# A change to a kernel

A Trainium2 kernel in Tile. Each change is traced through the code before it is run; then its result is given, and at the end why.

## The inputs

From the reference program:

~~~python
D_MODEL = 1024
BATCH = 1
SEQ = 1024
DEPTH = 2
GRID_W = 64
CTX_LEN = 256
EPS = 1e-6
GLA_HEADS = 4
GLA_DK = 32
GLA_DV = 64
GLA_K = GLA_HEADS * GLA_DK
GLA_V = GLA_HEADS * GLA_DV
GATE_RANK = 16
GATE_TEMP = 16.0
GLA_CHUNK = 64
DIFF_HEADS = 4
DIFF_DH = 64
DIFF_DV = 2 * DIFF_DH
DIFF_QK = DIFF_HEADS * 2 * DIFF_DH
DIFF_V = DIFF_HEADS * DIFF_DV
Q_BLOCK = 128
ROPE_BASE = 10000.0
AX_DIM = DIFF_DH // 2
POOL_WINDOWS = (2, 4, 8, 16)
POOL_CH = 64
POOL_W = len(POOL_WINDOWS) * POOL_CH
MIX_WIDTH = GLA_V + DIFF_V + POOL_W
IN_SIZES = (GLA_K, GLA_K, GLA_V, GLA_V, GATE_RANK, GATE_RANK, DIFF_QK, DIFF_QK, DIFF_V, POOL_W)
IN_COLS = GLA_K + GLA_K + GLA_V + GLA_V + GATE_RANK + GATE_RANK + DIFF_QK + DIFF_QK + DIFF_V + POOL_W
N_GROUPS = 4
EXPERTS_PER_GROUP = 4
N_EXPERTS = N_GROUPS * EXPERTS_PER_GROUP
TOP_K = 2
D_EXPERT = 512
MOE_BLOCK = 256
kernel_name = "hybrid_gla_diffattn_pool_hmoe_dit"
~~~

The reference program's inputs, by name, type and shape:

~~~text
x: float32 [1, 1024, 1024]
c: float32 [1, 1024]
ctx: float32 [1, 256, 1024]
c_ctx: float32 [1024]
w_mod: float32 [2, 1024, 6144]
b_mod: float32 [2, 6144]
norm1: float32 [2, 1024]
norm2: float32 [2, 1024]
w_in: float32 [2, 1024, 2592]
w_out: float32 [2, 1024, 1024]
gla_wa2_f: float32 [2, 16, 128]
gla_ba_f: float32 [2, 128]
gla_wa2_b: float32 [2, 16, 128]
gla_ba_b: float32 [2, 128]
gla_norm: float32 [2, 256]
lam_q1: float32 [2, 64]
lam_k1: float32 [2, 64]
lam_q2: float32 [2, 64]
lam_k2: float32 [2, 64]
diff_norm: float32 [2, 512]
pool_w: float32 [2, 4, 64, 64]
pool_scale: float32 [2, 256]
router_wg: float32 [2, 1024, 4]
router_bg: float32 [2, 4]
router_we: float32 [2, 1024, 16]
router_be: float32 [2, 16]
exp_w1: float32 [2, 16, 1024, 512]
exp_w3: float32 [2, 16, 1024, 512]
exp_w2: float32 [2, 16, 512, 1024]
final_norm: float32 [1024]
~~~

## The kernel

This version passes the check below. Parts that the changes do not touch are left out, as marked.

~~~python
import math
from contextlib import ExitStack
import concourse.bass as bass
import concourse.tile as tile
from concourse import mybir
from concourse._compat import with_exitstack
F32 = mybir.dt.float32
F32R = mybir.dt.float32r
BF16 = mybir.dt.bfloat16
I32 = mybir.dt.int32
AF = mybir.ActivationFunctionType
OP = mybir.AluOpType
# ... lines 13 to 15 left out
P = 128
D = 1024
KD = D // P
NCTX = 256
NLAT = 1024
NTOK = NCTX + NLAT
CT = NCTX // P
NTILE = NTOK // P
DEPTH = 2
# ... lines 25 to 27 left out
NG, EPG = 4, 4
NE = NG * EPG
DE = 512
NUNIT = 12
POOL_WINDOWS = (2, 4, 8, 16)
VGA = 304
N_TG = 14
G_QG, G_KG, G_OG, G_PL, G_KD, G_QD = 0, 1, 2, 4, 6, 10
# ... lines 36 to 41 stand in the diff
    return [(0, NCTX, 1), (NCTX, 512, 0), (NCTX + 512, 512, 0)]
@with_exitstack
def backbone_kernel(ctx: ExitStack, tc: tile.TileContext, x, ctx_in, cond, w_mod, b_mod, norm1, norm2, w_in_t, w_in_vg,
                    w_in_vd, w_out, wa2, gla_norm, lam_v, diff_norm, pool_w, pool_scale, router_w, router_b,
                    experts, final_norm, consts, rope, slot0, levels, edges, out, dbg=None, depth=DEPTH):
    nc = tc.nc
    dbg = dbg or {}
    def split(hi, lo, src):
        nc.scalar.activation(out=hi, in_=src, func=AF.Copy)
# ... lines 51 to 55 left out
    def rsqrt_seed(y, v):
        nc.vector.tensor_scalar(out=y.bitcast(I32), in0=v.bitcast(I32), scalar1=1, scalar2=None,
                                op0=OP.logical_shift_right)
        nc.vector.tensor_scalar(out=y.bitcast(I32), in0=y.bitcast(I32), scalar1=-1.0, scalar2=MAGIC,
                                op0=OP.mult, op1=OP.add)
    def rsqrt_step(y, t, v):
# ... lines 62 to 74 stand in the diff
    nc.sync.dma_start(out=cs, in_=consts)
    ident = cs[:, C_ID:C_ID + P]
    mask_d = [cs[:, C_MF:C_MF + P], cs[:, C_MB:C_MB + P]]
    u_d = [cs[:, C_UF:C_UF + 130], cs[:, C_UB:C_UB + 130]]
    blk1 = cs[:, C_BO:C_BO + 2]
    e16 = cs[:, C_E16:C_E16 + 16]
# ... lines 81 to 90 left out
    modd = dram.tile([DEPTH, 2, 6 * D], F32, name="modd")
# ... lines 92 to 107 left out
    NB = 3
    for l in range(depth):
# ... lines 110 to 112 left out
        tiles = list(range(t0, NTILE))
        cap = NTOK if not last else NLAT
        ns = NE * cap
        lst = ctx.enter_context(ExitStack())
        lp = lst.enter_context(tc.tile_pool(name=f"lp{l}", bufs=1))
        slots = dram.tile([ns, 3], F32, name=f"slots{l}")
        nc.scalar.dma_start(out=slots, in_=slot0[0:ns, :])
        cnt_i = lp.tile([P, NE], I32, name="cnt_i")
        ix = lp.tile([P, NB * NE], I32, name="ix")
        sw = lp.tile([P, NB * NE], F32, name="sw")
        yx = lp.tile([P, NB * NE], I32, name="yx")
# ... lines 124 to 127 left out
        di = lp.tile([P, NTILE, 2], I32, name="di")
# ... lines 129 to 139 left out
        with ExitStack() as st:
# ... lines 141 to 145 left out
            def load_raw(src, n):
                parts = 1 if n == P else 2
                raws = []
                for j in range(parts):
# ... lines 150 to 153 left out
                    raws.append(rv)
# ... lines 155 to 173 left out
            with ExitStack() as st1:
                sp = st1.enter_context(tc.tile_pool(name=f"s1{l}", bufs=2, reuse_waits="tile"))
# ... lines 176 to 180 left out
                def mod_round(lm, r):
# ... lines 182 to 185 left out
                    for k in range(KD):
# ... lines 187 to 193 left out
                        yield
# ... lines 195 to 200 left out
                    for g in range(4):
                        nc.scalar.dma_start(out=modd[lm, :, r * 2048 + g * 512:r * 2048 + (g + 1) * 512],
# ... lines 203 to 219 left out
                    yield
# ... lines 221 to 229 left out
                def front(ci):
                    ss = sp.tile([P, 2], F32, name="ss", tag="ss")
                    zf[ci] = hp.tile([P, 2, D], F32, name="zf", tag=f"hl{ci}", bufs=1)
                    for i in range(2):
                        sq = sp.tile([P, D], BF16, name="sq", tag="stg")
                        nc.scalar.activation(out=sq, in_=xf[ci][:, i, :], func=AF.Square, accum_out=ss[:, i:i + 1])
                    nc.vector.tensor_scalar(out=ss, in0=ss, scalar1=1.0 / D, scalar2=EPS, op0=OP.mult, op1=OP.add)
                    rs = rsqrt(sp, ss, [P, 2], "r2")
                    for i in range(2):
                        nc.vector.tensor_scalar(out=zf[ci][:, i, :], in0=xf[ci][:, i, :], scalar1=rs[:, i:i + 1], scalar2=None, op0=OP.mult)
                def turn(ci):
                    c = 1 if ci == 0 else 0
                    hh[ci] = hp.tile([P, KD, 256], F32R, name="hh", tag=f"hh{ci}", bufs=1)
                    for kp in range(KD // 2):
# ... lines 244 to 250 left out
                        for j in range(2):
                            k = 2 * kp + j
                            o = hf[:, k % 4, :]
                            if j == 0:
                                nc.scalar.activation(out=o, in_=tp[:, j, :], func=AF.Identity,
                                                     scale=mod_ab[:, l, c, 1, k:k + 1], bias=mod_ab[:, l, c, 0, k:k + 1])
# ... lines 257 to 259 left out
                        if kp % 2:
                            ks_ = slice(2 * kp - 2, 2 * kp + 2)
                            nc.scalar.activation(out=hh[ci][:, ks_, :], in_=hf, func=AF.Copy)
# ... lines 263 to 271 left out
                for i in range(2):
                    a = sp.tile([64, 256], F32, name=f"aT{i}", bufs=1)
                    nc.gpsimd.memset(a, 1.0)
                    aTs.append(a)
                w2 = sp.tile([64, 256], F32, name="w2", bufs=1)
                def vg_tile(ci, i):
                    t = 2 * ci + i
                    ps = mm_n(wv, VGA, t)
                    nc.scalar.activation(out=vg[:, t, :], in_=ps[:, 0:256], func=AF.Copy)
# ... lines 281 to 295 left out
                wt = [wp.tile([P, 2, KD, P], F32R, name="w", tag="w") for _ in range(2)]
# ... lines 297 to 300 left out
                if l == 0:
# ... lines 302 to 304 left out
                    for _ in mod_round(0, 0):
# ... lines 306 to 325 left out
                for p_, ci in enumerate(order):
# ... lines 327 to 329 left out
                    nc.scalar.activation(out=kT[:, off:off + 256], in_=ps[:, 0:256], func=AF.Copy)
# ... lines 331 to 333 left out
                    if aq:
                        za(*aq[0])
                        zq.append(aq.pop()[0])
                    if p_ + 2 < len(order):
                        front(order[p_ + 2])
                    if not (last and ci == 0):
                        ps = mm_t(wt[0], off, 256)
                        nc.scalar.activation(out=qT[:, off:off + 256], in_=ps[:, 0:256], func=AF.Copy, scale=GDK ** -0.5)
                    if zq:
                        zg(zq.pop())
                    if nx is not None:
# ... lines 345 to 348 left out
                    aq.append((ci, [vg_tile(ci, i) for i in range(2)]))
                mods = [(0, 1), (0, 2), (1, 0)] if l == 0 else [(1, 1), (1, 2)]
                def steps():
                    for a in mods:
                        yield from mod_round(*a)
                ms = steps()
                def ev_og(i):
                    def f(ps, off, n):
                        s = sp.tile([P, 512], F32, name="stg", tag="stg")
                        nc.scalar.activation(out=s[:, :n], in_=ps[:, :n], func=AF.Silu)
                        nc.scalar.dma_start(out=sgs[i, :, off:off + n], in_=s[:, :n])
# ... lines 360 to 363 left out
                def vd_batch(j, w, t):
                    ps = mm_n(w, 256, t)
                    s = sp.tile([P, 512], F32, name="vst", tag="stg")[:, 0:256]
                    nc.scalar.activation(out=s, in_=ps[:, 0:256], func=AF.Copy)
# ... lines 368 to 376 left out
                for ui, u in enumerate(seq):
# ... lines 378 to 386 left out
                    for bi, b in enumerate(bs):
                        b()
                        if aq:
                            za(*aq[0])
                            zq.append(aq.pop()[0])
# ... lines 392 to 396 left out
                        next(ms, None)
                    if ui == 2:
                        nc.scalar.activation(out=la, in_=la, func=AF.Exp, scale=-1.0)
                        nc.scalar.activation(out=la, in_=la, func=AF.Ln, bias=1.0)
                        nc.vector.tensor_tensor(out=la, in0=zm, in1=la, op=OP.subtract)
                for _ in ms:
# ... lines 403 to 414 left out
            wflag = gw.tile([1, 1], I32, name="wflag", bufs=1)
# ... lines 416 to 420 left out
            nc.sync.dma_start(out=gsq[:, 0, 0:4 * DHD], in_=lam_v[l:l + 1, :].to_broadcast([P, 4 * DHD]))
# ... lines 422 to 433 left out
            fw = list(range(NTILE))
            bw = list(range(CT - 1, -1, -1)) + list(range(NTILE - 1, CT - 1, -1))
# ... lines 436 to 442 left out
            def gla_decay(i):
# ... lines 444 to 451 left out
                nc.scalar.activation(out=ek, in_=cc[:, :, 0:P], func=AF.Exp, scale=-1.0)
# ... lines 453 to 468 left out
            def gla_att(i):
# ... lines 470 to 475 left out
                if i < NTILE - 1:
# ... lines 477 to 480 left out
                    nc.scalar.activation(out=g["kn"], in_=kps, func=AF.Copy)
                for d in aps:
                    am = gw.tile([P, GH, P], F32, name="am", tag=f"am{d}", bufs=1)
                    nc.vector.tensor_tensor(out=am, in0=aps[d], in1=mask_d[d].rearrange("p (o t) -> p o t", o=1).to_broadcast([P, GH, P]),
                                            op=OP.mult)
                    g["am", d] = am
            def gla_out(i):
# ... lines 488 to 490 left out
                for d, t in enumerate(slot_t[i]):
# ... lines 492 to 494 left out
                    for pr in range(2):
                        for s in range(1 if spi is None else 2):
                            for q in range(2):
                                h = 2 * pr + q
                                nc.tensor.matmul(ops[64 * q:64 * q + 64, pr, :],
                                                 lhsT=(vg[:, t, 64 * h:64 * h + 64], None if spi is None else spi[:, d, 64 * h:64 * h + 64])[s],
                                                 rhs=(g["am", d], qe[d][i % 2])[s][:, h, :], start=(s == 0), stop=(s == 1 or spi is None),
                                                 tile_position=(0, 64 * q))
                    if t not in seen:
                        seen.add(t)
                        nc.scalar.activation(out=oT[:, :, tsl(t)], in_=ops, func=AF.Copy)
                    else:
                        nc.vector.tensor_tensor(out=oT[:, :, tsl(t)], in0=oT[:, :, tsl(t)], in1=ops, op=OP.add)
                if i < NTILE - 1:
# ... lines 509 to 511 left out
                    if spi is None:
# ... lines 513 to 558 left out
            def gla_general():
                nq = [0]
                for d in range(2):
                    ue = gw.tile([P, 2, 130], F32, name="ue", tag="cc", bufs=1)[:, :, 0:P]
                    nc.sync.dma_start(out=ue, in_=edges[d])
                    st_ = None
                    for i, t in enumerate((fw, bw)[d]):
# ... lines 566 to 610 left out
                        if i < NTILE - 1:
# ... lines 612 to 626 left out
                            st_ = sn
# ... lines 628 to 647 left out
                def f(ps, off, n):
                    s = stg()
                    nc.scalar.activation(out=s[:, :n], in_=ps[:, :n], func=AF.Copy)
                    nc.gpsimd.dma_start(out=dst[:, off:off + n], in_=s[:, :n])
# ... lines 652 to 654 left out
                def f(ps, off, n):
                    s = stg()
                    m = max(0, NCTX - off)
                    if m:
                        nc.scalar.activation(out=s[:, :m], in_=ps[:, :m], func=AF.Copy, scale=sc)
                    if n > m:
                        o = off + m - NCTX
                        cos, sin = rp[:, 0, o:o + n - m], rp[:, 1, o:o + n - m]
                        sw = gw.tile([P, 512], F32, name="sw", tag="sw", bufs=1)[:, 0:n - m]
                        pv, sv = ps[:, m:n], s[:, m:n]
                        nc.vector.stream_shuffle(sw, pv, [(i + 16) % 32 for i in range(32)])
                        nc.vector.scalar_tensor_tensor(out=sv, in0=pv, scalar=sc, in1=cos, op0=OP.mult, op1=OP.mult)
                        nc.vector.scalar_tensor_tensor(out=sw, in0=sw, scalar=sc, in1=sin, op0=OP.mult, op1=OP.mult)
                        nc.vector.tensor_tensor(out=sv, in0=sv, in1=sw, op=OP.add)
                    shl = gw.tile([P, 2, 512], F32R, name="shl", tag="shl")
                    split(shl[:, 0, :n], shl[:, 1, :n], s[:, :n])
                    late.append(lambda: nc.scalar.dma_start(out=dst[:, :, off:off + n].rearrange("a p n -> p a n"),
                                                            in_=shl[:, :, :n].bitcast(F32)))
# ... lines 673 to 679 left out
            done = 0
            npc = len(pieces)
            for ui, (g, ev, lat) in enumerate(seq):
# ... lines 683 to 686 left out
                for bi, (off, n) in enumerate(cl):
# ... lines 688 to 691 left out
                    while pieces and (npc - len(pieces)) * (nb - 512) < done * npc:
# ... lines 693 to 706 left out
        def hbuf(nm, i):
            return wop.tile([P, 2, NTOK], F32R, name=nm, tag=f"{nm}{i}")
        qlz, kks, qhs = [], [], []
        for i in range(2):
            for arr, nm in ((qlz, "ql"), (kks, "kk"), (qhs, "qh")):
                arr.append(hbuf(nm, i))
        qsl = slice(t0 * P, NTOK)
        def head_load(h):
# ... lines 715 to 719 left out
            for kp, qp in parts:
                if kp is not None:
# ... lines 722 to 734 left out
        with ExitStack() as st:
            ap_ = ast.enter_context(tc.tile_pool(name=f"at{l}", bufs=1, reuse_waits="tile"))
            wk = ast.enter_context(tc.tile_pool(name=f"aw{l}", bufs=2, reuse_waits="tile"))
# ... lines 738 to 740 left out
            nt = len(tiles)
# ... lines 742 to 745 left out
            def pool_ops():
# ... lines 747 to 769 left out
                def scale(i, so, n):
# ... lines 771 to 774 left out
                def mat(i, off, n):
# ... lines 776 to 778 left out
                    nc.scalar.activation(out=mix[:, 6 + i, off:off + n], in_=ps[:, :n], func=AF.Copy, scale=psc[:, i:i + 1])
                for i in range(2):
                    pools.append(lambda i=i: load(i))
                    cur = pt_
                    for j in range(2 * i + 2):
                        done = j - 2 * i
                        if done < 0:
                            dsts = [(0, P, sums[j % 2])]
                        elif done == 0:
# ... lines 788 to 790 left out
                        for p0, p1, dst in dsts:
                            pools.append(lambda dst=dst, cur=cur, p0=p0, p1=p1, j=j: add(dst, cur, p0, p1, j))
                        cur = sums[j % 2]
                    pools.append(lambda i=i: edges(i))
                    for so, do, n in seqs:
                        pools.append(lambda i=i, so=so, n=n: (scale(i, so, n), sub(so, n)))
                    for off, n, c in chunks_of(l):
                        if not (last and c):
                            pools.append(lambda i=i, off=off, n=n: mat(i, off, n))
# ... lines 800 to 816 left out
            def expo(u, m):
# ... lines 818 to 822 left out
                nc.scalar.activation(out=pe[:, :nk], in_=u["S", m], func=AF.Exp, bias=u["mx", m], scale=1.0, accum_out=acc)
# ... lines 824 to 842 left out
            def evac(u, j0):
                if ("tp", j0) in u:
                    tp = u["tp", j0]
                    nc.scalar.activation(out=u["aT"][:, j0 * P:j0 * P + tp.shape[-1]], in_=tp, func=AF.Copy)
# ... lines 847 to 851 left out
            def norm_ops(h, oh):
                sqt = wk.tile([P, NTOK], F32, name="osq", tag="osq", bufs=1)
                var = wk.tile([P, nt], F32, name="ovar", tag="ovar", bufs=1)
                yv = wk.tile([P, nt], F32, name="ory", tag="ory", bufs=1)
                tv = wk.tile([P, nt], F32, name="ort", tag="ort", bufs=1)
                def a():
                    nc.gpsimd.tensor_tensor(out=sqt[:, qsl], in0=oh[:, qsl], in1=oh[:, qsl], op=OP.mult)
                def b():
                    vps = pS.tile([P, 512], F32, name="vps", tag="pb", bufs=1)
                    for t in tiles:
# ... lines 862 to 866 left out
                    rsqrt_seed(yv, var)
                def c():
                    rsqrt_step(yv, tv, var)
                def d(off, n):
                    bps = pS.tile([P, 512], F32, name="obp", tag="pb", bufs=1).rearrange("p (a b) -> p a b", a=4)
                    for i in range(n // P):
                        c0 = off // P + i - t0
                        nc.tensor.matmul(bps[:, i, :], lhsT=yv[:, c0:c0 + 1].to_broadcast([P, P]), rhs=ident)
# ... lines 875 to 887 left out
            def wslot(k, q):
# ... lines 889 to 892 left out
                else:
                    nm = ("ql0", "kk0", "qh0", "ql1", "kk1", "qh1")[q - 2]
                    wks[k] = wop.tile([P, 2, NTOK], F32R, name="wk" + nm, tag=nm)[:, :, 0:D]
# ... lines 896 to 903 left out
            def wsplit(j, eng):
                wslot(KO[j], j)
                w = wks[KO[j]]
                nc.scalar.activation(out=w[:, 0, :], in_=wraw[j], func=AF.Copy)
                eng.tensor_tensor(out=w[:, 1, :], in0=wraw[j], in1=w[:, 0, :].bitcast(F32), op=OP.subtract)
            t0r = tiles[0] * P
# ... lines 910 to 920 left out
            def wout_step(i):
                r = i - (len(order) - nt)
# ... lines 923 to 942 left out
            units = []
            todo = []
            ohs = {}
            seq_t = tiles
            order = [(h, t) for h in range(DH) for t in seq_t]
            for i in range(len(order) + 3):
                cur = None
                if i < len(order):
# ... lines 951 to 957 left out
                    units.append(cur)
                p1, p2, p3 = [units[i - j] if j <= i < len(order) + j else None for j in (1, 2, 3)]
# ... lines 960 to 962 left out
                for _ in range(len(todo) if i == len(order) else min(1, len(todo)) if i < len(order) else 0):
# ... lines 964 to 990 left out
                if p3:
                    nc.scalar.activation(out=p3["oh"][:, p3["t"] * P:(p3["t"] + 1) * P], in_=pb[:, 0:P], func=AF.Copy)
# ... lines 993 to 1012 left out
            wk = st.enter_context(tc.tile_pool(name=f"ow{l}", bufs=2, reuse_waits="tile"))
            bc = {}
            xts = {}
            def x_in(i):
                if i >= nt:
                    return
                r0 = tiles[i] * P
# ... lines 1020 to 1027 left out
            for c in ((0,) if last else (1, 0)):
                for nm, off in (("g1", 2 * D), ("sc2", 4 * D), ("sh2", 3 * D)):
                    bc[nm, c] = op1.tile([P, D], F32, name=f"{nm}{c}")
# ... lines 1031 to 1033 left out
            tot = op1.tile([P, NE], F32, name="tot")
            capb = op1.tile([P, NE], F32, name="capb")
# ... lines 1036 to 1039 left out
            for ci, c in enumerate((0,) if last else (1, 0)):
                for nm, off in (("g1", 2 * D), ("sc2", 4 * D), ("sh2", 3 * D)):
                    nc.sync.dma_start(out=bc[nm, c], in_=modd[l, c:c + 1, off:off + D].to_broadcast([P, D]))
                    if ci == 0 and nm == "g1":
                        x_in(0)
                if ci == 0:
                    nc.sync.dma_start(out=wrt, in_=router_w[l])
                    nc.sync.dma_start(out=cbr, in_=router_b[l:l + 1, :].rearrange("o (u n) -> o u n", u=1).to_broadcast([P, 2, 20]))
# ... lines 1048 to 1058 left out
            def tl(nm, shape, n, dt=F32):
                bufs = 3 if nm in ("eg", "wt", "rk", "rbs", "rm", "hot", "eb") else 2 if nm in ("rr", "rw") else 1
                if not n:
                    return wk.tile([P] + shape, dt, name=nm, tag=nm, bufs=bufs)
                return wk.tile([P, 3] + shape[1:], dt, name=nm, tag=nm, bufs=bufs)[:, 0:n]
            def bcx(v, shape):
                return v.to_broadcast([P] + shape)
            def route_a(ts):
                n = len(ts)
                a, b = ts[0], ts[0] + n
                L = lg[:, a:b, 0:4]
                E = lg[:, a:b, 4:20]
                r4b = r4.rearrange("p (o f) -> p o f", o=1).to_broadcast([P, n, 4])
                def first_hot(vals, mx, nm, o):
                    q = tl(nm, [n, 4], n)
# ... lines 1074 to 1079 left out
                    k = tl(nm + "k", [n, 1], n)
# ... lines 1081 to 1087 left out
                ogx = og.rearrange("p t (g o) -> p t g o", o=1).to_broadcast([P, n, 4, 4])
# ... lines 1089 to 1100 left out
                hot = tl("hot", [n, 2, NE], n)
                for j in range(n):
                    nc.vector.tensor_tensor(out=hot[:, j].rearrange("p z (g e) -> p z g e", g=4),
                                            in0=og[:, j, :].rearrange("p (z g e) -> p z g e", z=1, e=1).to_broadcast([P, 2, 4, 4]),
                                            in1=o12[:, j].rearrange("p z (g e) -> p z g e", g=1).to_broadcast([P, 2, 4, 4]), op=OP.mult)
                eb = tl("eb", [n, NE], n, BF16)
# ... lines 1107 to 1114 left out
            def route_mm(ts):
                n, hot, eb, eg, wt = T[ts[0]]
                rp_ = small[:, 32:32 + 2 * n * NE].rearrange("p (a t e) -> p a t e", a=2, e=NE)
                nc.tensor.matmul(rp_[:, 0], lhsT=ltb, rhs=eb)
                nc.tensor.matmul(rp_[:, 1], lhsT=onesb, rhs=eb)
                T[ts[0]] += (rp_,)
            def route_b(ts):
                n, hot, eb, eg, wt, rp_ = T[ts[0]]
                a, b = ts[0], ts[0] + n
                sv = sva[:, a:b]
                rk = tl("rk", [n, NE], n)
                q = tl("rq", [n, 2, NE], n)
                r_ = tl("rj", [n, 2, 1], n)
                lt = tl("rlt", [n, 2, 4], n)
                rm = tl("rm", [n, 2, 1], n)
# ... lines 1130 to 1152 stand in the diff
                t = ts[j]
                R = tl("rr", [2, P], 0)
                nc.vector.tensor_tensor(out=R, in0=it.rearrange("p (o q) -> p o q", o=1).to_broadcast([P, 2, P]),
                                  in1=bcx(rm[:, j], [2, P]), op=OP.is_equal)
                hb = tl("rh", [2, NB * NE], 0)
                eng.tensor_tensor(out=hb.rearrange("p z (b e) -> p z b e", b=NB),
                                  in0=bs[:, j].rearrange("p z (b e) -> p z b e", e=1).to_broadcast([P, 2, NB, NE]),
                                  in1=hot[:, j].rearrange("p z (b e) -> p z b e", b=1).to_broadcast([P, 2, NB, NE]), op=OP.mult)
                rhs = tl("rw", [2, 4, NB * NE], 0)
                eng.tensor_tensor(out=rhs, in0=hb.rearrange("p z (v q) -> p z v q", v=1).to_broadcast([P, 2, 4, NB * NE]),
                                  in1=sva[:, t].rearrange("p z (v q) -> p z v q", q=1).to_broadcast([P, 2, 4, NB * NE]), op=OP.mult)
                T["t", t] = (R, rhs)
            def route_s(t):
                R, rhs = T["t", t]
                for z in range(2):
                    nc.tensor.matmul(slp, lhsT=R[:, z, :], rhs=rhs[:, z], start=(t == tiles[0] and z == 0), stop=(t == tiles[-1] and z == 1))
            def route_c(ts):
                n, hot, rk = T[ts[0]][0], T[ts[0]][1], T[ts[0]][6]
                q = tl("sq_", [n, 2, NE], n)
                for j in range(n):
                    nc.gpsimd.tensor_tensor(out=rk[:, j, :], in0=rk[:, j, :], in1=capb, op=OP.add)
                    nc.gpsimd.tensor_tensor(out=q[:, j], in0=hot[:, j], in1=rk[:, j:j + 1, :].to_broadcast([P, 2, NE]), op=OP.mult)
                w = NE // 2
                while w:
                    nc.gpsimd.tensor_tensor(out=q[:, :, :, 0:w], in0=q[:, :, :, 0:w], in1=q[:, :, :, w:2 * w], op=OP.add)
                    w //= 2
# ... lines 1179 to 1185 stand in the diff
                            route_t(ts, j, eng)
# ... lines 1187 to 1194 stand in the diff
                if n == 0:
                    tms[i] = wk.tile([P, D], F32, name="tm3", tag="tm3")
                    sss[i] = wk.tile([P, 2], F32, name="ss3", tag="ss3")
                tm, xt, ss = tms[i], xts[i], sss[i]
                nc.vector.tensor_tensor(out=tm[:, ns_], in0=yp, in1=bc["g1", c][:, ns_], op=OP.mult)
                nc.vector.tensor_tensor(out=xt[:, ns_], in0=xt[:, ns_], in1=tm[:, ns_], op=OP.add)
                nc.vector.tensor_tensor(out=tm[:, ns_], in0=xt[:, ns_], in1=bc["sc2", c][:, ns_], op=OP.mult)
                sq = wk.tile([P, 512], BF16, name="sq3", tag="sq3")
# ... lines 1203 to 1220 stand in the diff
                if j == 0:
                    hts[i] = wk.tile([P, KD, P], F32, name="h2T", tag="h2T")
                tp = tpt[j]
                for q in range(4):
                    k = 4 * j + q
                    nc.tensor.transpose(tp[:, q, :], tms[i][:, k * P:(k + 1) * P], ident)
                nc.scalar.activation(out=hts[i][:, 4 * j:4 * j + 4, :], in_=tp, func=AF.Copy)
            def logits(i):
                c = 1 if tiles[i] < CT else 0
                for k in range(KD):
                    nc.tensor.matmul(small[:, 0:20], lhsT=hts[i][:, k, :], rhs=wrt[:, k, :], start=(k == 0), stop=(k == KD - 1))
                nc.vector.scalar_tensor_tensor(out=lg[:, tiles[i], :], in0=small[:, 0:20], scalar=sss[i], in1=cbr[:, c, :],
                                               op0=OP.mult, op1=OP.add)
            def mix_in(i):
                if i >= nt:
# ... lines 1236 to 1238 left out
                r0 = tiles[i] * P
                nc.scalar.activation(out=mh, in_=mix[:, :, r0:r0 + P], func=AF.Copy)
# ... lines 1241 to 1250 left out
            fin(0)
# ... lines 1252 to 1256 left out
            slp = py.tile([P, 4, NB * NE], F32, name="slp")
            batches = {j[-1]: tiles[j[0]:j[-1] + 1] for j in [(0, 2), (3, 5)] + ([(6, 6), (7, 7)] if last else [(6, 7), (8, 8), (9, 9)])}
            pend = []
            def slot():
                if pend:
                    pend.pop(0)()
            for i in range(1, nt + 1):
                if i < nt:
# ... lines 1265 to 1270 left out
                if i == 1:
                    for c in ((0,) if last else (1, 0)):
                        o = small[:, 200 + 32 * c:220 + 32 * c]
                        for k in range(KD):
                            nc.tensor.matmul(o, lhsT=mod_sh[:, l, c, k:k + 1].to_broadcast([P, P]), rhs=wrt[:, k, :],
                                             start=(k == 0), stop=(k == KD - 1))
                        nc.vector.tensor_tensor(out=cbr[:, c, :], in0=o, in1=cbr[:, c, :], op=OP.add)
                if i < nt:
                    slot()
                    proj(i, 0, range(4, KD))
                logits(i - 1)
# ... lines 1282 to 1291 stand in the diff
                    slot()
# ... lines 1293 to 1312 stand in the diff
            nc.sync.dma_start(out=dbg["xb"], in_=xb[P:])
            nc.sync.dma_start(out=dbg["h2"], in_=h2s)
        with ExitStack() as st:
            wk = st.enter_context(tc.tile_pool(name=f"mw{l}", bufs=2, reuse_waits="tile"))
            mp1 = st.enter_context(tc.tile_pool(name=f"m1{l}", bufs=1, reuse_waits="tile"))
            pm_ = st.enter_context(tc.tile_pool(name=f"pm{l}", bufs=1, space=PSUM))
            RAW = 8
            g2b = {}
            for c in ((0,) if last else (0, 1)):
                g2b[c] = mp1.tile([P, D], F32, name=f"g2{c}")
            swc = mp1.tile([P, NB * NE], F32, name="swc")
            eo = [EPG * g + i for i in range(EPG) for g in (0, 2, 1, 3)]
            seq = [(e, u) for e in eo for u in range(NUNIT)]
            raws = []
            def fetch():
                if seq:
                    e, u = seq.pop(0)
                    raw = wk.tile([P, D], F32, name="eraw", tag="eraw", bufs=RAW)
                    nc.sync.dma_start(out=raw, in_=experts[l, e, u])
                    raws.append(raw)
            def load_unit(u, more=True):
                raw = raws.pop(0)
                w = wk.tile([P, 2, D], F32R, name="ew", tag="ew", bufs=13)
                nc.scalar.activation(out=w[:, 0, :], in_=raw, func=AF.Copy)
                eng = nc.gpsimd if u % 3 == 2 else nc.vector
                eng.tensor_tensor(out=w[:, 1, :], in0=raw, in1=w[:, 0, :].bitcast(F32), op=OP.subtract)
                if more:
                    fetch()
                return w
# ... lines 1342 to 1357 stand in the diff
                def half(j, tag="xtp"):
                    tp = pm_.tile([P, 4, P], F32, name="xtp", tag=tag, bufs=1 if tag == "xtp" else 2)
                    for i in range(4):
                        nc.tensor.transpose(tp[:, i, :], g[:, (4 * j + i) * P:(4 * j + i + 1) * P], ident)
                    split(xh[:, 4 * j:4 * j + 4, :], xl[:, 4 * j:4 * j + 4, :], tp)
                    nc.vector.tensor_copy(out=xt[0][:, 4 * j:4 * j + 4, 0:P // 2], in_=xl[:, 4 * j:4 * j + 4, 0:P // 2].bitcast(F32))
                return half
            def gain(n, w, wc):
                yt = wk.tile([P, D], F32, name="yt", tag="yt")
                if not last:
                    nc.scalar.activation(out=yt[0:n], in_=g2b[1][0:n], func=AF.Copy, scale=wc[0:n])
                    nc.vector.scalar_tensor_tensor(out=yt[0:n], in0=g2b[0][0:n], scalar=w[0:n], in1=yt[0:n], op0=OP.mult, op1=OP.add)
                return yt
            def scatter(yt, y, n, w, yidx):
                if last:
                    nc.vector.scalar_tensor_tensor(out=yt[0:n], in0=y[0:n], scalar=w[0:n], in1=g2b[0][0:n], op0=OP.mult, op1=OP.mult)
# ... lines 1374 to 1377 left out
            def block(xt, units, wl_, wc_, yidx, side, s):
                xh, xl = xt[0][:, :, P // 2:], xt[1]
                gts = []
                def gtr(g, hf):
# ... lines 1382 to 1387 left out
                    gts.append((gh, gl))
                gs = []
                for hf in range(2):
                    hps = pm_.tile([P, 4, P], F32, name="hps", tag="hps" + s, bufs=2).rearrange("p a b -> p (a b)")
                    for u in range(4):
                        w = units[4 * hf + u]
                        for i in range(2):
                            k = 2 * u + i
                            mm3(hps, xh[:, k, :], xl[:, k, :], w[:, 0, i * 512:(i + 1) * 512], w[:, 1, i * 512:(i + 1) * 512],
                                k == 0, k == KD - 1)
                        if u == 3:
                            g = wk.tile([P, 256], F32, name="g", tag=f"g{s}2", bufs=1)
                            nc.scalar.activation(out=g, in_=hps[:, 0:256], func=AF.Silu)
                            nc.vector.tensor_tensor(out=g, in0=g, in1=hps[:, 256:512], op=OP.mult)
                            gs.append(g)
# ... lines 1403 to 1406 left out
                for f in range(4):
                    gh, gl = gts[f // 2]
                    w = units[8 + f]
# ... lines 1410 to 1419 left out
            def block_half(xt, units, wl_, wc_, yidx):
# ... lines 1421 to 1436 left out
                for hf, q0, n in ((0, 0, 2), (1, 0, 1), (1, 1, 1)):
                    w_ = n * P
                    hps = pm_.tile([P, 2, w_], F32, name="hps", tag="hpse", bufs=2)
                    for k in range(KD):
                        wu = units[4 * hf + k // 2][:, :, (k % 2) * 512:(k % 2 + 1) * 512].rearrange("p a (w q) -> p a w q", w=2)
                        wu = wu[:, :, :, q0 * P:q0 * P + w_]
                        pass2(hps, xw[:, k, 0:P], xw[:, k, R:P], wu[:, 0], wu[:, 1], k == 0, k == KD - 1)
# ... lines 1444 to 1447 left out
                    nc.scalar.activation(out=sv, in_=hps[R:], func=AF.Copy)
                    nc.vector.tensor_tensor(out=sv, in0=hps[0:R], in1=sv, op=OP.add)
                    nc.scalar.activation(out=g, in_=sv[:, 0], func=AF.Silu)
                    nc.vector.tensor_tensor(out=g, in0=g, in1=sv[:, 1], op=OP.mult)
                    gs.append((g, 2 * hf + q0, n))
                yps = pm_.tile([P, 2, 512], F32, name="yps", tag="yps", bufs=1)
                for f in range(4):
                    for n in range(2):
                        ns_ = slice(n * 512, (n + 1) * 512)
                        w = units[8 + f]
# ... lines 1458 to 1461 left out
                for n in range(2):
                    ns_ = slice(n * 512, (n + 1) * 512)
                    nc.scalar.activation(out=s[0:R, ns_], in_=yps[R:, n, :], func=AF.Copy)
                    nc.vector.tensor_tensor(out=s[0:R, ns_], in0=yps[0:R, n, :], in1=s[0:R, ns_], op=OP.add)
                scatter(yt, s, R, wl_, yidx)
            def col(e, b):
# ... lines 1468 to 1479 stand in the diff
                nc.vector.tensor_tensor(out=sw, in0=sw, in1=swc, op=OP.subtract)
            cnt = nc.values_load(cnt_i[0:1, eo[0]:eo[0] + 1], min_val=0, max_val=cap)
            gg[0] = gather(ix[:, col(eo[1], 0)], "xg0")
            gg[1] = gather(ix[:, col(eo[1], 1)], "xg1")
            for ei, e in enumerate(eo):
                x0, x1, x2 = xt_[ei % 2], xt_[2], xt_[(ei + 1) % 2]
                with tc.If(cnt > P + P // 2) as big:
                    g2 = gather(ix[:, col(e, 2)], "yt")
                    p2 = prep(g2, x2)
# ... lines 1489 to 1491 left out
                    block(x1, units, sw[:, col(e, 1)], swc[:, col(e, 1)], yx[:, col(e, 1)], side1, "e")
                    with tc.If(cnt > 2 * P + P // 2) as big2:
                        block(x2, units, sw[:, col(e, 2)], swc[:, col(e, 2)], yx[:, col(e, 2)], idle, "e")
                        with tc.If(cnt > 3 * P):
                            for t in tiles:
# ... lines 1497 to 1500 left out
                            with tc.For_i(e * cap + 3 * P, e * cap + cnt, P) as i:
                                sd = wk.tile([P, 3], F32, name="sd", tag="sd", bufs=1)
                                nc.sync.dma_start(out=sd, in_=slots[bass.ds(i, P), :])
                                si = wk.tile([P, 2], I32, name="si", tag="si", bufs=1)
                                nc.vector.tensor_copy(out=si, in_=sd[:, 0:2])
                                p3 = prep(gather(si[:, 0:1], "yt"), x1)
# ... lines 1507 to 1512 left out
                                block(x1, units, sd[:, 2:3], sd[:, 1:2], si[:, 1:2], idle, "e")
                    with big2.Else():
                        with tc.If(cnt > 2 * P):
                            block_half(x2, units, sw[:, col(e, 2)], swc[:, col(e, 2)], yx[:, col(e, 2)])
                with big.Else():
                    with tc.If(cnt > P):
                        block_half(x1, units, sw[:, col(e, 1)], swc[:, col(e, 1)], yx[:, col(e, 1)])
                nxt = []
                nx = {}
                def side(u):
                    if ei + 1 == NE:
                        return
                    f = eo[ei + 1]
                    nxt.append(load_unit(u))
# ... lines 1527 to 1529 left out
                    if u in (4, 8):
                        nx["p"] = prep(gg[j], (x2, x1)[j])
                    if u in (4, 6, 8, 10):
                        nx["p"](u // 2 % 2)
                    if u in (6, 10) and ei + 2 < NE:
                        gg[j] = gather(ix[:, col(eo[ei + 2], j)], f"xg{j}")
                block(x0, units, sw[:, col(e, 0)], swc[:, col(e, 0)], yx[:, col(e, 0)], side, "")
                if ei + 1 < NE:
                    units, cnt = nxt, nx["c"]
# ... lines 1539 to 1541 left out
        with ExitStack() as st:
            op1 = st.enter_context(tc.tile_pool(name=f"cb{l}", bufs=1))
            wk = st.enter_context(tc.tile_pool(name=f"cw{l}", bufs=3))
            fn = op1.tile([P, D], F32, name="fn")
            nc.scalar.dma_start(out=fn, in_=final_norm.to_broadcast([P, D]))
            for t in tiles:
# ... lines 1548 to 1551 left out
                ss = wk.tile([P, 1], F32, name="ss4", tag="ss4")
                nc.scalar.activation(out=sq, in_=xt, func=AF.Square, accum_out=ss)
                nc.vector.tensor_scalar(out=ss, in0=ss, scalar1=1.0 / D, scalar2=EPS, op0=OP.mult, op1=OP.add)
                rs = rsqrt(wk, ss, [P, 1], "r4")
# ... lines 1556 to 1563 left out
def layout(i):
# ... lines 1565 to 1599 left out
    ex = np.empty((DEPTH, NE, NUNIT, P, D), np.float32)
    for src, o in ((i["exp_w1"], 0), (i["exp_w3"], 256)):
        v = src.reshape(DEPTH, NE, 4, 2, P, 2, 256).transpose(0, 1, 5, 2, 4, 3, 6)
        ex[:, :, 0:8].reshape(DEPTH, NE, 2, 4, P, 2, 512)[..., o:o + 256] = v
    ex[:, :, 8:12] = i["exp_w2"].reshape(DEPTH, NE, 4, P, D)
# ... lines 1605 to 1608 left out
def constants():
# ... lines 1610 to 1642 left out
    s0 = np.zeros((NE * NTOK, 3), np.float32)
    s0[:, 1] = np.arange(NE * NTOK) % P
# ... lines 1645 to 1664 left out
def kernel(**inputs):
# ... lines 1666 to 1668 left out
    from concourse import mybir as _mybir
    from concourse.bass_utils import run_bass_kernel_spmd as _run
# ... lines 1671 to 1673 left out
    for name in _ORDER:
        arrays[f"in_{name}_dram"] = given[name]
        args.append(nc.dram_tensor(f"in_{name}_dram", given[name].shape, _mybir.dt.from_np(given[name].dtype),
                                   kind="ExternalInput").ap())
    args.append(nc.dram_tensor("out_0_dram", (NLAT, D), _mybir.dt.float32, kind="ExternalOutput").ap())
# ... lines 1679 to 1682 left out
~~~

## The check

Each version is built for the chip and then run in the instruction-level simulator with its race detector on. The run must end, and the outputs must be finite and agree with the reference within bounds. A version can fail by a data race, a semaphore race, a deadlock, NaN or inf, wrong values, a read of memory that it has not written, or a refusal by the build. The simulator fills memory that was never written with NaN and refuses most reads of bytes that still belong to an earlier tile. Tile gives a tile its slot at its first write; tiles of one tag take their slots in the order in which the code first writes them, while other ready work may be reordered; a deadlock over slots is found when the kernel is built. The race detector takes semaphore waits and drains, with what follows from them, as order. Queue order serves between TensorE's matmuls and transposes, except in the row-tile case below; on another engine it does not order a compute instruction's write after an earlier compute instruction's read, whatever the distance. It also counts as data races, when nothing orders them, two engines on one PSUM bank and 32-partition quadrant, reads included; two matmuls from different row tiles of one tiling mode into one bank and quadrant; and two Pool instructions in which different Q7 cores both read or both write the same 16 partitions, the cores being counted from each operand's start partition. A wait on an engine's compute instruction covers its earlier compute instructions. Most reads of SBUF or PSUM bytes last written under another tensor's name are refused, padding included.

## Change 1, to the kernel above

~~~diff
--- before.py
+++ after.py
@@ -36,6 +36,7 @@
 C_ID, C_MF, C_MB, C_UF, C_UB, C_LT, C_BO = 0, 128, 256, 384, 514, 644, 772
 C_E16, C_R4, C_PR, C_IW, C_END = 774, 790, 794, 858, 860
 MAGIC = 1597463007.0
+STOP = object()
 GLA_CLIP = 33.0
 GLA_RANGE = math.exp(-32.0)
 def chunks_of(layer):
@@ -62,13 +63,28 @@
         nc.vector.tensor_tensor(out=t, in0=y, in1=y, op=OP.mult)
         nc.vector.scalar_tensor_tensor(out=t, in0=t, scalar=-0.5, in1=v, op0=OP.mult, op1=OP.mult)
         nc.vector.scalar_tensor_tensor(out=y, in0=t, scalar=1.5, in1=y, op0=OP.add, op1=OP.mult)
+    def rsqrt_ops(y, t, v):
+        nc.vector.tensor_scalar(out=y.bitcast(I32), in0=v.bitcast(I32), scalar1=1, scalar2=None,
+                                op0=OP.logical_shift_right)
+        yield
+        nc.vector.tensor_scalar(out=y.bitcast(I32), in0=y.bitcast(I32), scalar1=-1.0, scalar2=MAGIC,
+                                op0=OP.mult, op1=OP.add)
+        for _ in range(3):
+            yield
+            nc.vector.tensor_tensor(out=t, in0=y, in1=y, op=OP.mult)
+            yield
+            nc.vector.scalar_tensor_tensor(out=t, in0=t, scalar=-0.5, in1=v, op0=OP.mult, op1=OP.mult)
+            yield
+            nc.vector.scalar_tensor_tensor(out=y, in0=t, scalar=1.5, in1=y, op0=OP.add, op1=OP.mult)
     def rsqrt(pool, v, shape, name):
         y = pool.tile(shape, F32, name=name + "y", tag=name + "y")
         t = pool.tile(shape, F32, name=name + "t", tag=name + "t")
-        rsqrt_seed(y, v)
-        for _ in range(3):
-            rsqrt_step(y, t, v)
+        weave(rsqrt_ops(y, t, v))
         return y
+    def weave(*gens):
+        gens = list(gens)
+        while gens:
+            gens = [g for g in gens if next(g, STOP) is not STOP]
     cpool = ctx.enter_context(tc.tile_pool(name="const", bufs=1))
     dram = ctx.enter_context(tc.tile_pool(name="dram", bufs=1, space=DRAM))
     cs = cpool.tile([P, C_END], F32, name="cs")
@@ -1130,23 +1146,36 @@
                 bs = tl("rbs", [n, 2, NB], n)
                 for j in range(n):
                     nc.vector.tensor_tensor(out=rk[:, j, :], in0=rp_[:, 0, j, :], in1=tot, op=OP.add)
+                    yield
                     nc.vector.tensor_tensor(out=tot, in0=tot, in1=rp_[:, 1, j, :], op=OP.add)
+                    yield
                 for j in range(n):
                     nc.vector.tensor_tensor(out=q[:, j], in0=hot[:, j], in1=rk[:, j:j + 1, :].to_broadcast([P, 2, NE]), op=OP.mult)
+                    yield
                 nc.vector.tensor_reduce(out=r_, in_=q, axis=AX.X, op=OP.add)
+                yield
                 for j in range(n):
                     nc.vector.tensor_tensor(out=lt[:, j], in0=thr.rearrange("p (o f) -> p o f", o=1).to_broadcast([P, 2, 4]),
                                             in1=bcx(r_[:, j], [2, 4]), op=OP.is_gt)
+                    yield
                 nc.vector.tensor_reduce(out=rm, in_=lt, axis=AX.X, op=OP.add)
+                yield
                 gs = tl("gs", [n, 1], n)
                 nc.vector.tensor_reduce(out=gs, in_=eg, axis=AX.X, op=OP.add)
+                yield
                 nc.vector.scalar_tensor_tensor(out=rm, in0=rm, scalar=float(P), in1=r_, op0=OP.mult, op1=OP.add)
+                yield
                 den = tl("den", [n, 1], n)
                 nc.vector.scalar_tensor_tensor(out=den, in0=wt, scalar=1.0, in1=gs, op0=OP.add, op1=OP.mult)
+                yield
                 nc.vector.tensor_tensor(out=bs, in0=lt[:, :, :, 1:4], in1=lt[:, :, :, 0:3], op=OP.subtract)
+                yield
                 nc.vector.reciprocal(out=den, in_=den)
+                yield
                 nc.vector.tensor_copy(out=sv[:, :, 0, 3:4], in_=den)
+                yield
                 nc.vector.tensor_tensor(out=sv[:, :, 1, 3:4], in0=wt, in1=den, op=OP.mult)
+                yield
                 T[a] += (rk, bs, rm)
             def route_t(ts, j, eng):
                 n, hot, eb, eg, wt, rp_, rk, bs, rm = T[ts[0]]
@@ -1179,7 +1208,7 @@
                 nc.gpsimd.tensor_copy(out=di[:, ts[0]:ts[0] + n, :], in_=q[:, :, :, 0])
             def route_steps(ts, lead, gap, eng):
                 n = len(ts)
-                st_ = [lambda: None] * lead + [lambda: (route_mm(ts), route_b(ts))]
+                st_ = [lambda: None] * lead + [lambda: (route_mm(ts), weave(route_b(ts)))]
                 for j in range(n + gap):
                     def f(j=j):
                         if j < n:
@@ -1187,8 +1216,9 @@
                         if j >= gap:
                             route_s(ts[j - gap])
                     st_.append(f)
-                return st_ + [lambda: route_c(ts)]
-            tms, sss = {}, {}
+                done.append(ts)
+                return st_
+            tms, sss, done = {}, {}, []
             def evac_y(i, n, yp):
                 c = 1 if tiles[i] < CT else 0
                 ns_ = slice(n * 512, (n + 1) * 512)
@@ -1203,18 +1233,20 @@
                 nc.scalar.activation(out=sq, in_=xt[:, ns_], func=AF.Square, accum_out=ss[:, n:n + 1])
                 if n == 0:
                     nc.vector.tensor_scalar(out=ss[:, 0:1], in0=ss[:, 0:1], scalar1=1.0 / D, scalar2=EPS, op0=OP.mult, op1=OP.add)
-            def fin(i):
+            def fin_ops(i):
                 ss = sss[i]
                 nc.gpsimd.dma_start(out=xb[(tiles[i] + 1) * P:(tiles[i] + 2) * P, :], in_=xts[i])
                 nc.vector.scalar_tensor_tensor(out=ss[:, 0:1], in0=ss[:, 1:2], scalar=1.0 / D, in1=ss[:, 0:1], op0=OP.mult, op1=OP.add)
-                sss[i] = rsqrt(wk, ss[:, 0:1], [P, 1], "r3")
+                y, t = [wk.tile([P, 1], F32, name=nm, tag=nm) for nm in ("r3y", "r3t")]
+                sss[i] = y
+                yield
+                yield from rsqrt_ops(y, t, ss[:, 0:1])
+            def fin(i):
+                weave(fin_ops(i))
             def h2_out(i):
                 c = 1 if tiles[i] < CT else 0
-                if i == nt - 1:
-                    nc.vector.scalar_tensor_tensor(out=tms[i], in0=tms[i], scalar=sss[i], in1=bc["sh2", c], op0=OP.mult, op1=OP.add)
-                else:
-                    nc.scalar.activation(out=tms[i], in_=tms[i], func=AF.Copy, scale=sss[i])
-                    nc.gpsimd.tensor_tensor(out=tms[i], in0=tms[i], in1=bc["sh2", c], op=OP.add)
+                nc.scalar.activation(out=tms[i], in_=tms[i], func=AF.Copy, scale=sss[i])
+                nc.gpsimd.tensor_tensor(out=tms[i], in0=tms[i], in1=bc["sh2", c], op=OP.add)
                 nc.gpsimd.dma_start(out=h2s[tiles[i] * P:(tiles[i] + 1) * P, :], in_=tms[i])
             hts = {}
             def turn2(i, j):
@@ -1282,10 +1314,18 @@
                 if i < nt:
                     evac_y(i, 0, ypt[2 * (i % 2)])
                     h2_out(i - 1)
+                else:
+                    h2_out(i - 1)
                 if i - 1 in batches:
                     route_a(batches[i - 1])
-                    if i < nt:
+                    if i < nt - 1:
                         pend += route_steps(batches[i - 1], 2, 2, nc.gpsimd)
+                    else:
+                        for f in pend:
+                            f()
+                        pend.clear()
+                        if i == nt - 1:
+                            done.append(batches[i - 1])
                 slot()
                 if i < nt:
                     proj(i, 1, range(4))
@@ -1293,20 +1333,29 @@
                     turn2(i, 0)
                     proj(i, 1, range(4, KD))
                     evac_y(i, 1, ypt[2 * (i % 2) + 1])
-                    fin(i)
-                    slot()
-            h2_out(nt - 1)
+                    if i < nt - 1:
+                        fin(i)
+                        slot()
+                    else:
+                        prev = batches[nt - 2]
+                        route_mm(prev)
+                        weave(fin_ops(i), route_b(prev))
+                        route_t(prev, 0, nc.gpsimd)
             lasts = batches[nt - 1]
-            fs = route_steps(lasts, 0, 0, nc.vector)
-            for f in pend + fs[:-1]:
-                f()
+            route_mm(lasts)
+            weave(route_b(lasts))
+            route_t(lasts, 0, nc.vector)
+            route_s(prev[0])
+            route_s(lasts[0])
+            done.append(lasts)
             nc.vector.tensor_copy(out=cnt_i, in_=tot)
             pd = tl("pd", [NB * NE], 0)
             nc.vector.tensor_scalar(out=pd, in0=slp[:, 0, :], scalar1=lane, scalar2=None, op0=OP.mult)
             for o, q in ((ix, 1), (yx, 2)):
                 nc.vector.scalar_tensor_tensor(out=o, in0=slp[:, q, :], scalar=lane, in1=pd, op0=OP.add, op1=OP.subtract)
             nc.vector.tensor_copy(out=sw, in_=slp[:, 3, :])
-            fs[-1]()
+            for ts in done:
+                route_c(ts)
         mst.close()
         if "cnt" in dbg and l == 0:
             nc.sync.dma_start(out=dbg["cnt"], in_=cnt_i)
@@ -1342,16 +1391,18 @@
             st.enter_context(tc.manual_schedule())
             for _ in range(RAW):
                 fetch()
-            units = [load_unit(0, False) for u in range(7)]
-            for _ in range(7):
-                fetch()
-            for c in g2b:
-                nc.sync.dma_start(out=g2b[c], in_=modd[l, c:c + 1, 5 * D:6 * D].to_broadcast([P, D]))
             def gather(idx, tag):
                 g = wk.tile([P, D], F32, name="xg", tag=tag, bufs=2 if tag == "yt" else 1)
                 nc.gpsimd.indirect_dma_start(out=g, out_offset=None, in_=h2s,
                                              in_offset=bass.IndirectOffsetOnAxis(ap=idx, axis=0))
                 return g
+            units = [load_unit(u, False) for u in range(3)]
+            gg = [None, None]
+            for b in (1, 0):
+                gg[b] = gather(ix[:, eo[0] + b * NE:eo[0] + b * NE + 1], f"xg{b}")
+            units += [load_unit(u, False) for u in range(3, 7)]
+            for _ in range(7):
+                fetch()
             xt_ = [[mp1.tile([P, KD, n], F32R, name=f"x{n}{i}") for n in (P + P // 2, P)] for i in range(3)]
             def prep(g, xt):
                 xh, xl = xt[0][:, :, P // 2:], xt[1]
@@ -1468,12 +1519,13 @@
                 return slice(b * NE + e, b * NE + e + 1)
             def idle(u):
                 pass
-            gg = [gather(ix[:, col(eo[0], b)], f"xg{b}") for b in range(2)]
+            for b in (1, 0):
+                pf = prep(gg[b], xt_[2 * b])
+                pf(0, ("hps", "xtp")[b])
+                pf(1, ("hpse", "hpse")[b])
             units += [load_unit(u) for u in range(7, NUNIT)]
-            for b in range(2):
-                pf = prep(gg[b], xt_[2 * b])
-                pf(0, ("xtp", "hps")[b])
-                pf(1, ("hpse", "hpse")[b])
+            for c in g2b:
+                nc.sync.dma_start(out=g2b[c], in_=modd[l, c:c + 1, 5 * D:6 * D].to_broadcast([P, D]))
             if not last:
                 nc.vector.tensor_scalar(out=swc, in0=ix, scalar1=NCTX, scalar2=None, op0=OP.is_lt)
                 nc.vector.tensor_tensor(out=swc, in0=swc, in1=sw, op=OP.mult)
~~~

### Trace

1. Hunks in order.
 - `STOP = object()`: a module constant.
 - `rsqrt_ops` generator and `weave`; `rsqrt` now runs through them. VectorE only, tags `…y` and `…t`.
 - `route_b` gains yields and touches `rk`, `tot`, `rp_` in `small`, `lt`, `rm`, `gs`, `den`, `bs`, `sva`.
 - `route_steps` weaves `route_b`, drops `route_c`, and records `ts` in `done`.
 - `fin` becomes `fin_ops`; `h2_out` always uses ScalarE then GpSimd.
 - Loop: `h2_out(nt-1)` moves into trip `nt`; `pend` is flushed at `nt-1`; batch `nt-2` is handled directly.
 - Tail: both last `route_s` calls, then every `route_c`.
 - MoE: gathers and `prep` move earlier, the `g2b` loads later, and two PSUM tags swap.

2. Generators. `next(g, STOP) is not STOP` keeps a generator while it yields None and drops it at its return. `rsqrt_ops` runs the shift, the MAGIC operation, then three triples. That is the old seed and three steps with the same operands. `route_b` ends with a yield and then `T[a] += (rk, bs, rm)`. `weave` resumes it once more, so the tuple has 9 entries before `route_t` unpacks it. An un-iterated `route_b` would emit nothing, but both direct calls and the lambda are wrapped in `weave`.

3. Names. `done` was an integer in the GLA stage (`done = 0`) and is reset there before its loop; `pool_ops` has its own local. The routing stage sets `[]` in each layer before `route_steps` is called. `weave` is defined after `rsqrt` but before any call. These close.

4. Batches, layer 0: nt = 10, keys 2, 5, 7, 8, 9. Trips i = 3, 6, 8 satisfy `i < nt - 1` and queue steps. At i = 9 `route_a(batches[8])` runs, `pend` is emptied and `[8]` is appended to `done`. `prev = batches[nt - 2]` is key 8. Trip 10 calls `route_a(batches[9])` with `pend` empty. Last layer: nt = 8, keys 2, 5, 6, 7; i = 3, 6 queue, i = 7 takes key 6, i = 8 takes key 7. `prev` exists in both.

5. Does `slp` receive each tile once? For n = 3, gap = 2, the steps j = 0..4 call `route_s` for j = 2, 3, 4: three tiles. The flush completes the batches before `prev`. Then `route_s(prev[0])` and `route_s(lasts[0])` follow, the latter with `stop`. The start stays with `tiles[0]`, z = 0. The order is unchanged. `slp` is its own PSUM tile, so a `start` in `small` cannot clear its bits; the Trainium skill's PSUM page limits that clear to the bank written.

6. `tot` is a running sum: the `route_b` order is batches 0, 1, 2, `prev`, `lasts`. Flushing before `prev` preserves ranks. `cnt_i` is copied after `route_b(lasts)`. Closed.

7. Tags `rr` and `rw` have two slots. `route_t(prev)` and `route_t(lasts)` are both written before `route_s(prev[0])`. The flushed `route_s` calls free earlier slots, so exactly two are live. `rh` has one slot, read by `rhs` at once.

8. Tag `hot` has three slots and `rk` has three. `route_c` reads `T[ts[0]][1]` and `[6]`, and now comes after the loop for all batches. Layer 0 writes `hot` five times. The fourth, at i = 9, needs the slot of batch 0, whose last reader is `route_c(batches[2])`, emitted later. Is this a cycle?
 The operands of that `route_c` are `hot` and `rk` of batch 0, `capb`, a `sq_` tile and `di`. None depends on the fourth `hot`. `sq_` tiles are first written in code order, and batch 0 heads `done`. Thus it is ready once its own `route_b` and its `route_t` readers finish. Tile may place ready work ahead of blocked work, so GpSimd can run it and free the slot. `rk` frees the same way: the fourth `rk` waits for `route_c` of batch 0 and the fifth for batch 1. Each has only older data as input.
 In strict per-engine order it would be different. GpSimd would meet `route_t(prev, 0, nc.gpsimd)` first, which needs the fourth `hot`, and `route_c` would stand behind it: a cycle. `tc.manual_schedule()` is printed only inside the MoE stack, after routing has closed. The routing stack's opening lines are left out, so this remains the chief risk. The printed code shows a ready releaser and no cycle.

9. `route_c` changes `rk` in place by `capb`. The readers of `rk` in `route_b` precede it, and `route_t` uses `rm`, `bs`, `hot`. Dependencies on `hot` and `rk` are tracked by tile, so early placement is ordered. Every batch is in `done` once, including key nt-2 and `lasts`; `di` is complete.

10. `fin_ops(i)` woven with `route_b(prev)`: one touches `sss`, `r3y`, `r3t`, `xts`; the other the routing tiles and `small`. No shared bytes. `sss[i] = y` is set before its first yield, and the values are finished before `h2_out` and `logits` in trip nt.

11. `h2_out(nt-1)` overwrites `tms[nt-1]` after `logits(nt-1)`. `turn2(i, 0)` is printed in the trip before; the second half is on left-out lines, yet must precede the `logits` that reads all of `hts`. The new branch uses ScalarE scale and a GpSimd add, SBUF only. It is the same arithmetic.

12. PSUM: `rp_` at n = 1 covers `small` columns 32 to 63, logits 0 to 19. VectorE reads and matmuls in the one bank are serialized by Tile, which tracks the bank. `route_b` on GpSimd would be illegal, but it stays on VectorE.

13. MoE units. Eight raws are fetched; 3 + 4 loads without a refill leave one, then seven fetches give eight. Units 7 to 11 pop and refill as before. `ew` has 13 slots for 12 units. Passing the real `u` puts units 2 and 5 on GpSimd over SBUF operands, which is legal.

14. Gathers. `eo[0] + b * NE` equals `col(eo[0], b)`. `ix` is written before, and `h2s` rows come from `h2_out`, whose last call is earlier in code. `xg0` and `xg1` are distinct tags. GpSimd order sub(2), gathers, sub(5) has no loop: the gathers need no later unit, and the fetches filling units 3 to 6 were issued first.

15. `prep`: b = 1 uses `xt_[2]` with tags `xtp`, `hpse`; b = 0 uses `xt_[0]` with `hps`, `hpse`. `hpse` has two slots. Tile shape [P, 4, P] is the same 2 KiB bank. `x0 = xt_[0]` and `x1 = xt_[2]` match. `xt_` is allocated before.

16. `g2b` is loaded after unit 11's fetch. Its readers `gain` and `scatter` run inside blocks, all later. The sync queue ahead waits on raw slots whose readers are already issued. Closed.

17. Weighing: values, counts, bounds and PSUM use agree. The riskiest access is the fourth `hot`/`rk` write against deferred `route_c`. It is released by the readiness of `for ts in done: route_c(ts)` for batch 0, provided routing is not in fixed order. The forecast is a pass, with a build-time slot deadlock as the main alternative.

Verdict before the run: it passes the check (chance of passing: 62 in 100).

### Result

The version deadlocked.

~~~text
DeadlockException: Deadlock detected!
Tile hot_11336 (needed by I-11337, InstTensorTensor from kernel.py::1119) is waiting for a slot of tag 'hot' (without tag= or offset=, a tile's tag is its name) of pool 'ow0' (bufs=3); all of that tag's slots are held by hot_10441, hot_10855, hot_11164.
If the tiles on a line above must be live at the same time, raise bufs= for their tag or give some of them another tag.
  line 1731, in kernel: with _tile.TileContext(nc) as tc:
~~~

## Trying a fix

Line 1119 is the first `hot` multiply of `route_a`. The three holders match the layer-0 batches ending at 2, 5 and 7; the wanted tile is that of `batches[8]`, in trip 9. `route_c` reads `hot` and `rk`, but the change moved all its calls to `for ts in done`, after two more `route_a` calls. Step 8 named this wait but let a later `route_c` overtake it; the build found no such release, likely because an unprinted opening line fixes this stage's order. `rk`, also three slots, meets the same wait in `route_b(prev)` and `route_b(lasts)`. The repair must emit the oldest batch's `route_c` before a fourth batch is opened. Five slots per tag would add 2 * (384 + 192) = 1152 bytes per partition against an unprinted total; draining one batch adds none.

~~~diff
--- before.py
+++ after.py
@@ -1318,4 +1318,6 @@
                     h2_out(i - 1)
                 if i - 1 in batches:
+                    if len(done) == 3:
+                        route_c(done.pop(0))
                     route_a(batches[i - 1])
                     if i < nt - 1:
~~~

Layer 0 drains batch 0 at trip 9 and batch 1 at trip 10; the last layer drains batch 0 at trip 8. Their steps have run by then: eight steps, and four `slot()` calls in a full trip. Each batch still gets `route_c` once, and both `hot` and `rk` never exceed three live tiles. The remaining risk is a second fault, in the other tags or the reordered MoE opening, that this deadlock hid. A pass is more likely. Chance of passing: 80 in 100.

The patched version passed the check.

The run shows that no deadlock over slots is left and that the moved `route_c` calls keep the outputs right; the patched version was not run on a chip. The patch cures the fault. It gives up the deferral of two `route_c` calls in layer 0 and of one in the last layer. The fixed order blamed on an unprinted opening line was a guess, and the run does not test it.

## Why change 1 failed

The rule that decides the case: tiles of one tag are first written in code order, so a write beyond `bufs` has to wait for the last reader of an earlier tile; under strict per-engine order, a last reader that stands behind work needing that write can never run. In this build the releaser that stands later in the code was not placed ahead of the blocked write.

Before the change, `return st_ + [lambda: route_c(ts)]` kept `hot` and `rk` within their three slots: each queued batch ended with its own `route_c`. Why Tile did not move the deferred `route_c` forward is not on the printed lines.

On a chip. The build stops while the instructions are being ordered, so no program exists and nothing reaches a chip.

The trace in hindsight. Step 8 reached the place and closed it wrongly. It counted three slots and five writes and described the cycle under code order, then rested on "Tile may place ready work ahead of blocked work". The stated rule says that other ready work may be reordered, not that a releaser written later will be found.

Step 8 also said that under strict order GpSimd would meet `route_t(prev, 0, nc.gpsimd)` first. That is not refuted, but the write reported as blocked comes earlier in the code, in `route_a(batches[8])`. The last layer makes four `hot` tiles as well; it was not run alone. Step 17 repeated the closing of step 8, though it named a slot deadlock as the main alternative.

To carry over. When a change defers the last reader of a rotating tag to after a loop, count the tiles first written before that reader in code order against `bufs`, and where `tc.manual_schedule()` may fix the engines' order, do not count on the scheduler to move the releaser forward.
